# A change to a kernel

A Trainium2 kernel in raw Bass. Each change is traced through the code before it is run; then its result is given, and at the end why.

## The inputs

From the reference program:

~~~python
D_MODEL = 1024
BATCH = 1
SEQ = 256
DEPTH = 1
EPS = 1e-5
ROPE_THETA = 10000.0
GLA_HEADS = 4
GLA_DK = 64
GLA_DV = 128
GLA_GATE_RANK = 16
GLA_GATE_TEMP = 16.0
GLA_CHUNK = 64
GLA_QK = GLA_HEADS * GLA_DK
GLA_V = GLA_HEADS * GLA_DV
DIL_PAIRS = ((128, 1), (512, 4), (2048, 16))
DIL_GROUPS = 3
DIL_HEADS = 4
DIL_HEAD_DIM = 128
DIL_BLOCK = 128
DIL_W = DIL_GROUPS * DIL_HEADS * DIL_HEAD_DIM
DIL_OUT = DIL_HEADS * DIL_HEAD_DIM
N_BRANCHES = 2
MEM_LEN = 256
XATTN_HEADS = 4
XATTN_HEAD_DIM = 128
N_EXPERTS = 32
TOP_K = 4
D_FF = D_MODEL
SWIGLU_ALPHA = 1.702
SWIGLU_LIMIT = 7.0
MOE_BLOCK = 256
IN_SIZES = (GLA_QK, GLA_QK, GLA_V, GLA_V, GLA_GATE_RANK, DIL_W, DIL_W, DIL_W)
D_IN = 2 * GLA_QK + 2 * GLA_V + GLA_GATE_RANK + 3 * DIL_W
kernel_name = "hybrid_gla_dilated_moe_block"
~~~

The reference program's inputs, by name, type and shape:

~~~text
x: float32 [1, 256, 1024]
mem: float32 [1, 256, 1024]
positions: int32 [1, 256]
norm1_g: float32 [1, 1024]
w_in: float32 [1, 1024, 6160]
w_gla_a2: float32 [1, 16, 256]
b_gla_a2: float32 [1, 256]
gla_norm_g: float32 [1, 512]
w_branch_gla: float32 [1, 512, 1024]
w_branch_dil: float32 [1, 512, 1024]
w_branch_gate: float32 [1, 1024, 2048]
b_branch_gate: float32 [1, 2048]
w_mix_out: float32 [1, 1024, 1024]
norm2_g: float32 [1, 1024]
mem_norm_g: float32 [1, 1024]
w_xq: float32 [1, 1024, 512]
w_xkv: float32 [1, 1024, 1024]
w_xo: float32 [1, 512, 1024]
norm3_g: float32 [1, 1024]
w_router: float32 [1, 1024, 32]
b_router: float32 [1, 32]
w_gate: float32 [1, 32, 1024, 1024]
b_gate: float32 [1, 32, 1024]
w_up: float32 [1, 32, 1024, 1024]
b_up: float32 [1, 32, 1024]
w_down: float32 [1, 32, 1024, 1024]
b_down: float32 [1, 32, 1024]
final_norm_g: float32 [1024]
~~~

## The kernel

This version passes the check below. Parts that the changes do not touch are left out, as marked.

~~~python
from collections import namedtuple
from contextlib import ExitStack
import numpy as np
import concourse.bass as bass
from concourse import mybir
F32 = mybir.dt.float32
F16 = mybir.dt.float16
I32 = mybir.dt.int32
U32 = mybir.dt.uint32
ALU = mybir.AluOpType
ACT = mybir.ActivationFunctionType
AX = mybir.AxisListType.X
P = 128
T = 256
TT = T // P
D = 1024
C = D // P
# ... lines 18 to 28 left out
SLOTS = 64
EG = 4
# ... lines 31 to 33 left out
ROUNDS = T // SLOTS
# ... lines 35 to 43 left out
UNIT = 2048
NSLOT = 8
WIDE = 2 * UNIT
# ... lines 47 to 54 left out
HALF = UNIT
# ... lines 56 to 62 left out
for _h in range(0, NH, 2):
# ... lines 64 to 66 left out
    FILLS += [f"pt{_h + _i}{g}" for _i in range(2) for g in range(NG)]
# ... lines 68 to 73 left out
FILLS += ["f_T0", "f_T1", "rt", "f_T2", "f_T3", "rl0", "rl1", "pos", "all"]
SUMS = [f"acc{t}{n}" for t in range(TT) for n in range(2)]
FILLS += SUMS
assert len(set(FILLS)) == len(FILLS)
# ... lines 78 to 81 left out
_N = _TURNED.index("f_T0")
BANK = {f: 4 + SUMS.index(f) if f in SUMS else i % BANKS if i < _N else (i - _N + 2) % 4 for i, f in enumerate(_TURNED)}
BANK["q_g1"] = BANKS - 1
TURN = {f: sum(BANK[e] == BANK[f] for e in FILLS[:i]) for i, f in enumerate(FILLS)}
USES = [sum(BANK[f] == b for f in FILLS) for b in range(BANKS)]
ExpertSems = namedtuple("ExpertSems", [
    "sel_ready", "selG_ready", "gathered", "xg_act", "xg_dve", "selT_full", "selT_act", "selT_dve", "h_full", "hs_act",
    "hs_dve", "T_full", "g_ready", "sg_ready", "act_ready", "y_full", "y_ready", "moe_chain", "lin_chain", "gu_used",
    "gu_half", "dn_used", "group_done", "late_ld"])
def _program(nc, A, out):
    ctx = ExitStack()
    with ctx:
        def sb(name, shape, dt=F32):
            return ctx.enter_context(nc.sbuf_tensor(name, shape, dt))
        def sem(name):
            return ctx.enter_context(nc.semaphore(name))
        ring = sb("ring", [P, NSLOT * WIDE])
        h = sb("h", [P, TT, D])
        reg_a = sb("reg_a", [P, C * T])
        reg_m = sb("reg_m", [P, C * T])
        reg_t = sb("reg_t", [P, C * T])
        reg_g = sb("reg_g", [P, 2 * C * T])
# ... lines 104 to 108 left out
        iota_s = sb("iota_s", [P, SLOTS])
        bT = sb("bT", [P, 2, C, E])
        g3 = sb("g3", [P, C])
        route = sb("route", [P, 3, TT, E])
        st = sb("st", [P, 64])
        nook = sb("nook", [P, UNIT // 2])
# ... lines 115 to 117 left out
        def region(r, at, *shape):
            n = int(np.prod(shape))
            v = r[:, at:at + n]
            if len(shape) == 1:
                return v
            names = "abcdef"[:len(shape)]
            return v.rearrange(f"p ({' '.join(names)}) -> p {' '.join(names)}",
                               **{k: s for k, s in zip(names[1:], shape[1:])})
        tri16, tri_s, ones = (region(nook, i * P, P) for i in range(3))
        w_rt = region(nook, 384, C, E)
        b_rt, fold = region(nook, 640, E), region(nook, 672, E)
        vT = region(nook, 704, 44)
        ssq = region(nook, 748, 4, TT, 4)
        slot = [region(ring, s * WIDE, WIDE) for s in range(NSLOT)]
# ... lines 132 to 136 left out
        S = region(ring, at + 11264, 2, 9 * P)
# ... lines 138 to 147 left out
               .rearrange("p (k n) -> p k n", k=2) for i in range(EARLY)]
        def parts(r, at, chunks):
            return r[:, at:at + chunks * T].bitcast(F16).rearrange("p (k c t) -> p k c t", k=2, c=chunks)
        def paired(u):
            return cut[u % EARLY].rearrange("p k (i c n) -> p k i c n", i=2, c=C)
# ... lines 153 to 159 stand in the diff
        memT = parts(reg_t, 0, C)
        hs = region(reg_t, 0, C, P)
        rtp = region(reg_t, 0, T)
        y = region(reg_t, 1024, 512)
        sel = reg_t[:, 1536:1536 + EG * SLOTS].bitcast(F16).rearrange("p (t n) -> p t n", t=TT)
        xn = region(reg_g, 0, TT, D)
        alr = region(reg_g, 2048, T)
        w2 = region(reg_g, 2304, T)
        trig = region(reg_g, 2688, 3, T)
        lnz = region(reg_g, 3456, TT, T)
        gates = region(reg_g, 0, 2 * C, T)
# ... lines 171 to 177 stand in the diff
        g_sb, sg_sb, l_sb = (region(flat_masks, i * 4 * SLOTS, 4, SLOTS) for i in range(3))
        ogT = parts(reg_o, 0, 4)
        odT = parts(reg_o, 1024, 4)
        oxT = parts(reg_t, 0, 4)
        actT = region(reg_l, 2048, C, SLOTS)
        gateT = region(reg_l, 2560, T)
        extra = (reg_g[:, WIDE // 2:], h[:].rearrange("p t d -> p (t d)"))
# ... lines 185 to 209 left out
        pt = [ctx.enter_context(nc.psum_tensor(f"bank{b}", [P, 512], F32)) for b in range(4)]
        sums = [ctx.enter_context(nc.psum_tensor(f"sums{t}", [P, D], F32)) for t in range(TT)]
        pt += [sums[t][:, n * 512:(n + 1) * 512] for t in range(TT) for n in range(2)]
# ... lines 213 to 217 left out
        f_high, f_low = sem("f_high"), sem("f_low")
# ... lines 219 to 236 left out
        fin_gain, gT_full, gT_done = sem("fin_gain"), sem("gT_full"), sem("gT_done")
        acc_full, fin_ss, fin_ready, stored = sem("acc_full"), sem("fin_ss"), sem("fin_ready"), sem("stored")
        fin_last = sem("fin_last")
        def expert_sems(prefix):
            names = ("sel_ready", "selG_ready", "gathered", "xg_act", "xg_dve", "selT_full", "selT_act", "selT_dve",
# ... lines 242 to 244 left out
            return ExpertSems(late_ld=[sem(f"{prefix}late_ld{s}") for s in range(NSLOT)], **z)
        first_round, more_rounds = expert_sems("a_"), expert_sems("b_")
        def take(eng, name):
            eng.wait_ge(full[BANK[name]], TURN[name] + 1)
            return pt[BANK[name]]
# ... lines 250 to 258 left out
        def bc(ap, n):
            return ap.unsqueeze(2).to_broadcast([ap.shape[0], ap.shape[1], n])
# ... lines 261 to 265 left out
        ORDER = [(0, 0), (1, 0), (0, 1), (1, 1), (2, 0), (2, 1)]
        UPE = len(ORDER)
        SPARE, EXTRA, ANNEX = 2, 8, 14
        HOMES = (SPARE, EXTRA, ANNEX)
        PART = UPE * (EG - 1) + 2
        nook_ld = [sem(f"nook_ld{i}") for i in range(2)]
        FIRST_PIECES = {v: 2 for v in range(NSLOT, NSLOT + UPE)}
        LAST_PIECES = {UPE * (EG - 1) + i: n for i, n in enumerate((2, 2, 2, 2, 2, 4))}
        LAST_PIECES.update({UPE * (EG - 2) + i: 2 for i in (4, 5)})
        SINGLY = UPE * (EG - 2)
        per_group = UPE * EG
# ... lines 277 to 280 left out
        piece_ld = {k: once[i] if i < len(once) else (sem(f"piece_ld{k[0]}_{k[1]}"), 0)
                    for i, k in enumerate(counted)}
        def piece_done(v, i):
            done, already = piece_ld[v, i]
# ... lines 285 to 296 stand in the diff
            if v % 2 or kind in ("first", "more") or is_held(kind, v) or is_held(kind, v + 1) \
                    or (kind == "held" and v == PART) \
                    or (kind == "last" and v >= SINGLY):
                return False
            return slot_of(kind, v) + 1 < NSLOT
        def before(kind, v):
            at = (RING.index(v) if kind == "held" else v) - NSLOT
            return RING[at] if kind == "held" and at >= 0 else at
        ARRIVES, PER_GROUP, landed = {}, {}, [0] * NSLOT
        for n, kind in enumerate(KINDS):
            start = list(landed)
            for v in range(per_group):
                s = slot_of(kind, v)
                if is_held(kind, v) or (kind == "last" and v in LAST_PIECES):
# ... lines 311 to 313 left out
                else:
                    landed[s] += 16 * (FIRST_PIECES.get(v, 1) if kind == "first" else 1)
                ARRIVES.setdefault((kind, v), (s, landed[s], n))
            PER_GROUP[kind] = [b - a for a, b in zip(start, landed)]
        def arrival(kind, v, k):
            if kind == "more":
                s = slot_of(kind, v)
                return more_rounds.late_ld[s], k * (16 * per_group // NSLOT) + 16 * (v // NSLOT + 1)
            s, count, n = ARRIVES[kind, v]
            if kind in ("steady", "later"):
                count = k * PER_GROUP[kind][s] + (count - n * PER_GROUP[kind][s])
            return first_round.late_ld[s], count
        block = ctx.enter_context(nc.Block())
        def expert_groups(eng, body, before_rounds=None, before_round=None, after_rounds=None):
            body(0, 0, first_round, "first")
            with eng.Fori(1, HELD_AT) as n:
                body(n, n, first_round, "steady")
            body(HELD_AT, HELD_AT, first_round, "held")
            with eng.Fori(HELD_AT + 1, ROUNDS_AT) as n:
                body(n, n, first_round, "later")
# ... lines 334 to 346 left out
            with eng.Fori(ROUNDS_AT, GROUPS - 1) as n:
                body(n, n, first_round, "later")
            body(GROUPS - 1, GROUPS - 1, first_round, "last")
        @block.sync
        def _(sp):
            xt_src = A["x"][0].rearrange("(t p) d -> p t d", p=P)
            for t in range(TT):
                sp.dma_start(h[:, t, :], xt_src[:, t, :]).then_inc(ld_x[t], 16)
            def columns(v, e, o, n):
                m, q = ORDER[v % UPE]
# ... lines 357 to 359 left out
            def load_pair(kind, v, e):
                s = slot_of(kind, v)
                sp.dma_start(ring[:, s * WIDE:(s + 2) * WIDE], columns(v, e, 0, 2 * WIDE).rearrange("e p n -> p (e n)"))\
                    .then_inc(first_round.late_ld[s], 16)
            def load(kind, v, e, piece=0, count=1):
                s = slot_of(kind, v)
                done = (more_rounds if kind == "more" else first_round).late_ld[s]
                n = WIDE // count
                o = piece * n
                if kind == "last" and v in LAST_PIECES:
                    done, _ = piece_done(v, piece)
                sp.dma_start(slot[s][:, o:o + n], columns(v, e, o, n).rearrange("e p n -> p (e n)")).then_inc(done, 16)
            def held(v, home, o, n, done):
                e = HELD_AT * EG + v // UPE
                sp.dma_start(home, columns(v, e, o, n).rearrange("e p n -> p (e n)")).then_inc(done, 16)
            def unit_left(v, e0, z):
                m, q = ORDER[v % UPE]
                e = v // UPE
                if m < 2:
                    sp.wait_ge((z.gu_half, z.h_full)[m], 2 * e0 + (2 * e + q + 1))
                else:
                    sp.wait_ge((z.dn_used, z.y_full)[q], e0 + (e + 1))
            def dense_left(i):
                u = max(u for u in range(len(HALVES)) if u % EARLY == i % EARLY)
                if i < EARLY:
                    sp.wait_ge(w_low, u + 1)
                else:
                    take(sp, LAST_FILL[HALVES[u]])
            first = [0]
            def first_unit():
                v = first[0]
                i = slot_of("first", v) - 1
                if v == 0:
                    take(sp, "pv1")
# ... lines 394 to 396 left out
                load("first", v, v // UPE)
                first[0] += 1
            def extra_half(i):
                n = WIDE // 2
                held(EXTRA, extra[i], i * n, n, extra_ld[i])
            for u, name in enumerate(HALVES):
                if u >= EARLY:
                    sp.wait_ge(w_low, u - EARLY + 1)
                o = 0
                if u == 0:
                    o = AHEAD
                    sp.dma_start(raw[0][:, 0:o], A["w_dense"][0, :, 0:o]).then_inc(ld_ahead, 16)
                sp.dma_start(raw[u % EARLY][:, o:], A["w_dense"][u, :, o:]).then_inc(half_ld[u % EARLY], 16)
                if u % 2 == 0 and u // 2 - EARLY in range(ANNEX_PIECES):
                    n = WIDE // ANNEX_PIECES
                    o = (u // 2 - EARLY) * n
                    held(ANNEX, annex[:, o:o + n], o, n, annex_ld)
                if name == "xo0":
                    take(sp, "bd3")
                    held(SPARE, spare[:, 0:WIDE // 2], 0, WIDE // 2, spare_ld)
                if u >= HALVES.index("gla1") and (u - HALVES.index("gla1")) % 2 == 0 and first[0] < NSLOT - EARLY:
                    first_unit()
            per = UPE * EG
            first_unit()
            take(sp, "xs3")
            held(SPARE, spare[:, WIDE // 2:], WIDE // 2, WIDE // 2, spare_ld)
            take(sp, "xt1")
            held(PART, nooks[0], 0, UNIT // 2, nook_ld[0])
            take(sp, "xpv1")
# ... lines 426 to 431 stand in the diff
            for name in SUMS:
                emptied(sp, name)
            extra_half(1)
            def reused(v, chunks, done, count):
                for piece, (used, at) in enumerate(((first_round.gu_used, chunks), (done, count))):
                    sp.wait_ge(used, at)
                    load("first", v, v // UPE, piece, FIRST_PIECES[v])
            reused(8, 1, first_round.gu_half, 1)
            reused(9, 2, first_round.h_full, 1)
            reused(10, 3, first_round.gu_half, 2)
            reused(11, 4, first_round.h_full, 2)
            reused(12, 5, first_round.dn_used, 1)
            reused(13, 6, first_round.y_full, 1)
            for v in range(14, per):
                unit_left(v - NSLOT, 0, first_round)
# ... lines 447 to 453 stand in the diff
                    if wide(kind, v):
                        slot_left(v)
                        slot_left(v + 1)
                        load_pair(kind, v, n * EG + v // UPE)
                    elif not (v % 2 and wide(kind, v - 1)):
# ... lines 459 to 465 stand in the diff
            with sp.Fori(1, HELD_AT) as n:
                body(n, "steady")
            body(HELD_AT, "held")
            with sp.Fori(HELD_AT + 1, ROUNDS_AT) as n:
                body(n, "later")
            sp.wait_ge(over_ready, 1)
            more = sp.value_load(over[0:1, 0:1], min_val=0, max_val=1)
            with sp.If(more > 0):
                with sp.Fori(0, ROUNDS - 1) as r:
                    with sp.Fori(0, GROUPS) as n:
                        sp.wait_ge(more_rounds.group_done, r * GROUPS + n + 1)
                        for v in range(per):
                            if v >= NSLOT:
                                unit_left(v - NSLOT, (r * GROUPS + n) * EG, more_rounds)
                            load("more", v, n * EG + v // UPE)
                sp.wait_ge(more_rounds.group_done, (ROUNDS - 1) * GROUPS + 1)
                sp.nop()
            with sp.Fori(ROUNDS_AT, GROUPS - 1) as n:
                body(n, "later")
            body(GROUPS - 1, "last")
            for t in range(TT):
                sp.wait_ge(fin_last, t + 1)
                sp.dma_start(out[0, t * P:(t + 1) * P, 512:], out_sb[:, t, 512:]).then_inc(stored, 16)
            sp.wait_ge(stored, 16 * 2 * TT)
        @block.gpsimd
        def _(pool):
# ... lines 492 to 514 left out
            pool.iota(iota_s[:], pattern=[[1, SLOTS]], base=1, channel_multiplier=0,
# ... lines 516 to 522 left out
            pool.dma_start(g3[:], A["norm3_g"]).then_inc(ld_route, 16)
# ... lines 524 to 537 left out
            pool.wait_ge(first_round.h_full, 2 * (EG * HELD_AT + SPARE // UPE) + 2)
# ... lines 539 to 544 left out
        def _(act):
            link = chain(act, act_chain)
            act.dma_start(vT[:], A["vecs"]).then_inc(ld_vecs, 16)
            def copy(dst, src):
                return act.activation(dst, src, ACT.Copy)
            def unscaled(dst, src):
                return act.activation(dst, src, ACT.Copy, scale=1 / WS)
# ... lines 552 to 554 left out
            def cut_ahead(name, ahead=2):
                while halves[0] < min(HALVES.index(name) + ahead + 1, len(HALVES)):
# ... lines 557 to 561 left out
                    act.activation(cut[u % EARLY][:, 0, :], raw[u % EARLY], ACT.Copy, scale=WS).then_inc(w_high, 1)
            def high(dst, src, scale):
                act.activation(dst, src, ACT.Copy, scale=scale).then_inc(x_high, 1)
# ... lines 565 to 568 left out
            def squares(norm, src, junk, t, part, n):
                act.activation(junk[:, t, part * n:(part + 1) * n], src[:, t, part * n:(part + 1) * n], ACT.Square,
                               accum_out=ssq[:, norm, t, part:part + 1]).then_inc(norm_ss, 1)
# ... lines 572 to 575 left out
            act.activation(cut[0][:, 0, 0:AHEAD], raw[0][:, 0:AHEAD], ACT.Copy, scale=WS).then_inc(ahead_act, 1)
# ... lines 577 to 583 left out
            act.activation(w_alr16[:, 0], w_alr, ACT.Copy, scale=WS).then_inc(alr_cut, 1)
# ... lines 585 to 594 left out
            act.activation(alr, b[:, 0:T], ACT.Identity, scale=1 / WS, bias=ident[:, 0:1]).then_inc(free_bank("alr"), 1)
# ... lines 596 to 601 left out
            for a in range(2):
                cut_ahead(f"r_g{a}")
                b = take(act, f"r_g{a}")
                act.activation(sr[:, :, a * 256:(a + 1) * 256], two_tiles(b), ACT.Tanh, scale=0.5 / WS)\
# ... lines 606 to 613 left out
            link(act.activation(lnz, lnz, ACT.Exp, scale=-1.0))
# ... lines 615 to 622 left out
            for fc in range(2):
                for t in range(TT):
                    if not (fc and t):
                        cut_ahead(f"k_d{fc}{t}")
                    for i in range(NSUB):
# ... lines 628 to 630 left out
                        act.activation(kS[:, fc, t, i, 0:(i + 1) * SUB], B[:, fc, t * P:t * P + (i + 1) * SUB],
                                       ACT.Exp, scale=-1.0, bias=B[:, fc, a0 + SUB // 2:a0 + SUB // 2 + 1])
                act.activation(kX[:, fc, :], B[:, fc, 0:P], ACT.Exp, scale=-1.0, bias=B[:, fc, P - 1:P])
# ... lines 634 to 653 left out
            def softmax_exp(hd):
                act.wait_ge(s_ready, hd + 1)
                for t, (c0, c1) in enumerate(((0, 3 * P), (3 * P, 9 * P))):
                    act.activation(S[:, hd % 2, c0:c1], S[:, hd % 2, c0:c1], ACT.Exp, scale=ATT_SCALE,
                                   bias=st[:, 36 + 2 * (hd % 2) + t:37 + 2 * (hd % 2) + t],
                                   accum_out=st[:, 40 + 2 * (hd % 2) + t:41 + 2 * (hd % 2) + t]).then_inc(s_exp, 1)
            def probs_T(hd):
                for g in range(NG):
                    b = take(act, f"pt{hd}{g}")
                    copy(PT[:, hd % 2, g, 0, :], b[:, 0:3 * P]).then_inc(p_high, 1)
            def branch_gates(q):
                cut_ahead(f"eg{q}")
                b = take(act, f"eg{q}")
                for i in range(2):
                    c = 2 * q + i
                    ins = act.activation(gates[:, c, :], b[:, i * T:(i + 1) * T], ACT.Tanh, scale=0.5 / WS,
# ... lines 670 to 728 left out
            def x_exp(hd):
                act.wait_ge(xs_max, hd + 1)
                b = pt[BANK[f"xs{hd}"]]
                for t in range(TT):
                    act.activation(xP[:, hd, t, :], b[:, t * M:(t + 1) * M], ACT.Exp, scale=ATT_SCALE,
# ... lines 734 to 755 left out
            def routed_T(q):
                b = take(act, f"f_T{q}")
                for i in range(2):
                    c = 2 * q + i
                    ins = act.activation(fT[:, c, :], b[:, i * T:(i + 1) * T], ACT.Copy, scale=g3[:, c:c + 1])
# ... lines 761 to 773 left out
            for part in range(2):
                cc = slice(4 * part, 4 * part + 4)
                for t in range(TT):
                    act.activation(f16[:, 0, t, cc], h[:, t, :].rearrange("p (c n) -> p c n", c=C)[:, cc], ACT.Copy,
                                   scale=st[:, 6 + t:7 + t]).then_inc(f_high, 1)
# ... lines 779 to 784 left out
            b = take(act, "all")
            act.activation(totals, b[:, 0:E], ACT.Relu, scale=0.5 / SLOTS, bias=neg_half[:, 0:1],
                           accum_out=st[:, 60:61]).then_inc(free_bank("all"), 1)
            residual(1, 0)
# ... lines 789 to 801 stand in the diff
                        copy(gateT[0:E, :], pt[3][0:E, 0:T]).then_inc(gT_done, 1)
                    act.wait_ge(z.h_full, k * 2 * EG + (2 * j + 1))
                    copy(hs[:, 0:4].rearrange("p c q -> p (c q)"), pt[0][:]).then_inc(z.hs_act, 1)
                    if j == 0:
                        act.wait_ge(z.selT_full, 2 * k + 1)
                        copy(selT[:, 0:2].rearrange("p e t s -> p (e t s)"), pt[2][:]).then_inc(z.selT_act, 1)
                    for i in range(2):
# ... lines 809 to 814 stand in the diff
            for t in range(TT):
                act.wait_ge(acc_full, 2 * t + 2)
                if t:
                    act.wait_ge(fin_gain, 1)
                act.activation(xn[:, t, :], sums[t][:], ACT.Square, accum_out=st[:, 56 + t:57 + t]).then_inc(fin_ss, 1)
            for t in range(TT):
# ... lines 821 to 823 left out
                act.activation(o, o, ACT.Copy, scale=st[:, 56 + t:57 + t]).then_inc(fin_ready, 1)
# ... lines 825 to 828 left out
        def _(dve):
# ... lines 830 to 838 left out
            def cut_ahead(name, ahead=2):
                while halves[0] < min(HALVES.index(name) + ahead + 1, len(HALVES)):
# ... lines 841 to 845 left out
            def low(dst, src, scale, hi):
                highs[0] += 1
                dve.wait_ge(x_high, highs[0])
                return dve.scalar_tensor_tensor(dst, src, scale, hi, ALU.mult, ALU.subtract)
# ... lines 850 to 870 left out
            def x_squares(t):
                dve.wait_ge(ld_x[t], 16)
                link(dve.tensor_tensor_reduce(out=xn[:, t, D // 2:], in0=h[:, t, D // 2:], in1=h[:, t, D // 2:], scale=1.0,
# ... lines 874 to 939 left out
            def rotary(name, dst, before):
                if before:
                    emptied(dve, before)
# ... lines 943 to 952 left out
            before = None
            for g in range(NG):
                for a in range(2):
                    rotary(f"q_d{g}{a}", qr[:, 2 * g + a], before)
                    before = f"q_d{g}{a}"
# ... lines 958 to 976 left out
            def rotary_keys(g, before):
                for a in range(2):
                    rotary(f"k_d{g}{a}", kr[:, 2 * g + a], before)
                    before = f"k_d{g}{a}"
                return before
            before = rotary_keys(0, before)
            before = rotary_keys(1, before)
# ... lines 984 to 1029 left out
            def scores(hd):
# ... lines 1031 to 1043 left out
                dve.tensor_tensor_reduce(out=S[:, i, 7 * P:9 * P], in0=b[:, 0:2 * P], in1=maskf[:, 4 * P:6 * P],
                                         scale=1.0, scalar=-3e38, op0=ALU.add, op1=ALU.max,
# ... lines 1046 to 1057 left out
            def probs_T(hd):
                for g in range(NG):
                    b = take(dve, f"pt{hd}{g}")
                    dve.wait_ge(p_high, NG * hd + g + 1)
                    dve.tensor_tensor(PT[:, hd % 2, g, 1, :], b[:, 0:3 * P], PT[:, hd % 2, g, 0, :], ALU.subtract)\
                        .then_inc(free_bank(f"pt{hd}{g}"), 1)
# ... lines 1064 to 1150 left out
            def routed_T(q):
                b = take(dve, f"f_T{q}")
                dve.tensor_tensor(fT[:, 2 * q:2 * q + 2, :], b[:].rearrange("p (a b) -> p a b", a=2),
                                  bc(g3[:, 2 * q:2 * q + 2], T), ALU.mult).then_inc(free_bank(f"f_T{q}"), 1)
# ... lines 1155 to 1162 left out
            def f_low_part(part, t):
                cc = slice(4 * part, 4 * part + 4)
                dve.wait_ge(f_high, TT * part + t + 1)
                hh = h[:, t, :].rearrange("p (c n) -> p c n", c=C)
                dve.scalar_tensor_tensor(f16[:, 1, t, cc], hh[:, cc], st[:, 6 + t:7 + t], f16[:, 0, t, cc],
                                         ALU.mult, ALU.subtract).then_inc(f_low, 1)
# ... lines 1169 to 1200 left out
            def gates_and_lows():
# ... lines 1202 to 1207 left out
                dve.tensor_tensor(gate, gate, bc(st[:, 54:56], E), ALU.mult).then_inc(gate_ready, 1)
            def body(n, k, z, kind):
                first, last = kind == "first", kind == "last"
# ... lines 1211 to 1215 left out
                for t in range(TT):
                    ins = dve.tensor_tensor(sel[:, t, :].rearrange("p (e s) -> p e s", e=EG),
                                            bc(place[:, t, bass.ds(n * EG, EG)], SLOTS), mid(iota_s[:], EG),
                                            ALU.is_equal)
                ins.then_inc(z.sel_ready, 1)
                if first:
# ... lines 1222 to 1232 stand in the diff
                    dve.wait_ge(z.group_done, n)
                for q in range(2):
                    for t in range(TT):
                        s4 = sel[:, t, :].rearrange("p (e s) -> p e s", e=EG)[:, 2 * q:2 * q + 2]
                        ins = dve.tensor_tensor(
                            selG[q][:, t], s4.unsqueeze(2).to_broadcast([P, EG // 2, 2, SLOTS]),
# ... lines 1239 to 1245 stand in the diff
                        dve.wait_ge(z.h_full, k * 2 * EG + (2 * j + 2))
                        dve.tensor_copy(hs[:, 4:8].rearrange("p c q -> p (c q)"), pt[1][:]).then_inc(z.hs_dve, 1)
                    for i in range(2):
                        if i:
                            hidden()
                        if i and j == 0:
                            dve.wait_ge(z.selT_full, 2 * k + 2)
                            dve.tensor_copy(selT[:, 2:4].rearrange("p e t s -> p (e t s)"), pt[3][:])\
                                .then_inc(z.selT_dve, 1)
                        cc = slice(4 * i, 4 * i + 4)
                        up = pt[i][:].rearrange("p (c b s) -> p b c s", c=4, b=2)
                        bias = [bT[:, b, cc, bass.ds(e, 1)].to_broadcast([P, 4, SLOTS]) for b in range(2)]
# ... lines 1258 to 1262 left out
                        link2(dve.tensor_scalar(l_sb, l_sb, LIMIT, -LIMIT, ALU.min, ALU.max))
                        dve.scalar_tensor_tensor(l_sb, l_sb, 1.0, g_sb,
                                                 ALU.add, ALU.mult).then_inc(z.lin_chain, 1)
                        dve.wait_ge(z.lin_chain, k * 2 * EG + (2 * j + i + 1))
# ... lines 1267 to 1272 stand in the diff
                dve.tensor_scalar(place, place, -float(SLOTS), None, ALU.add).then_inc(round_chain, 1)
                dve.wait_ge(round_chain, r + 2)
                dve.memset(st[:, 62:63], 0.0)
            def after_rounds():
                dve.tensor_scalar(place, place, float(SLOTS * (ROUNDS - 1)), None, ALU.add).then_inc(round_chain, 1)
# ... lines 1278 to 1280 left out
            def gained(t, i):
                dve.tensor_tensor(out_sb[:, t, i * 512:(i + 1) * 512], pt[4 + 2 * t + i][:],
# ... lines 1283 to 1294 left out
            for t in range(TT):
                dve.wait_ge(root_done, roots[0] - 1 + t)
                dve.scalar_tensor_tensor(out_sb[:, t, 512:], pt[5 + 2 * t][:], st[:, 56 + t:57 + t], gfin[:, 512:],
                                         ALU.mult, ALU.mult).then_inc(fin_last, 1)
        @block.tensor
        def _(pe):
            mm = pe.matmul
            def fill(name):
                if TURN[name]:
                    pe.wait_ge(free[BANK[name]], TURN[name])
                return pt[BANK[name]]
            def filled(ins, name):
                ins.then_inc(full[BANK[name]], 1)
            def weights(name):
                u = HALVES.index(name)
# ... lines 1310 to 1313 left out
            def feature_major(name, w, rhs, nk, col=0, chunk_ready=None):
                b = fill(name)
                for i in range(2):
                    o = col + i * P
                    for c in range(nk):
                        if chunk_ready and i == 0:
                            chunk_ready(c)
                        for k, (pw, px) in enumerate(PASSES):
                            ins = mm(b[:, i * T:(i + 1) * T], w[:, pw, c, o:o + P], rhs[:, px, c, :],
# ... lines 1323 to 1332 left out
            def token_major(name, w, lhs, nk, tiles, n, chunk_ready=None):
                b = fill(name)
                for i, t in enumerate(tiles):
                    for c in range(nk):
                        if chunk_ready and i == 0:
                            chunk_ready(c)
                        for k, (pw, px) in enumerate(PASSES):
                            ins = mm(b[:, i * n:(i + 1) * n], lhs[:, px, c, t * P:(t + 1) * P], w[:, pw, c, 0:n],
# ... lines 1341 to 1352 left out
            for _ in range(WARM):
                pe.transpose(pt[BANKS - 1][:, 0:P], ident[:], ident[:])
# ... lines 1355 to 1362 left out
            def highs_first(outs, w, cols, before):
                for k, (pw, px) in enumerate(PASSES):
                    for c in range(C):
                        before(k, c)
                        for b, o in zip(outs, cols):
                            ins = mm(b, w[:, pw, c, o:o + P], aT[:, px, c, :], start=(k == 0 and c == 0),
# ... lines 1369 to 1372 left out
            def cut_of(name):
                return cut[HALVES.index(name) % EARLY].rearrange("p k (c n) -> p k c n", n=width(name))
# ... lines 1375 to 1396 left out
            for i in range(2):
                for k, (pw, px) in enumerate(PASSES):
                    for j in range(4):
                        ins = mm(b[32 * j:32 * j + 32, 0:T], w_alr16[:, pw, 4 * i + j, :], aT[:, px, 4 * i + j, :],
# ... lines 1401 to 1407 left out
            for t in range(TT):
                ins = mm(b[:, t * T:(t + 1) * T], alr[:, t * P:(t + 1) * P], w2, start=True, stop=True)
            filled(ins, "lg")
            def rotary_halves(name):
                pe.wait_ge(w_low, HALVES.index(name) + 1)
                w = paired(HALVES.index(name))
                b = fill(name)
                for i in range(2):
                    for c in range(C):
                        for k, (pw, px) in enumerate(PASSES):
                            ins = mm(b[:, i * T:(i + 1) * T], w[:, pw, i, c, :], aT[:, px, c, :],
# ... lines 1419 to 1425 left out
            for fc in range(2):
                for t in range(TT):
                    ins = mm(b[:, fc * T + t * P:fc * T + (t + 1) * P], la[:, t, fc * P:(fc + 1) * P], tri16[:],
# ... lines 1429 to 1462 left out
            def dil_scores(a):
                def both(name, tiles):
                    heads = [(fill(f"s{2 * a + i}{name}"), slice(64 * i, 64 * i + 64)) for i in range(2)]
                    o = 0
                    for g, t in tiles:
                        n = (t + 1) * P
                        for j in range(2):
                            last = [mm(b[:, o:o + n], qr[hp, 2 * g + a, j, t * P:(t + 1) * P], kr[hp, 2 * g + a, j, 0:n],
# ... lines 1471 to 1477 left out
            def dil_transposes(hd):
                pe.wait_ge(s_prob, hd + 1)
                for g in range(NG):
                    b = fill(f"pt{hd}{g}")
                    for i, c0 in enumerate((g * P, 3 * P + g * T, 3 * P + g * T + P)):
                        ins = pe.transpose(b[:, i * P:(i + 1) * P], S[:, hd % 2, c0:c0 + P], ident[:])
                    filled(ins, f"pt{hd}{g}")
            def dil_out(a):
                b = fill(f"pv{a}")
                for i in range(2):
                    hd = 2 * a + i
                    for g in range(NG):
                        emptied(pe, f"pt{hd}{g}")
                        for pv, pp in PASSES:
                            mm(b[:, i * T:(i + 1) * T], vd[:, pv, 0, g * 512 + hd * P:g * 512 + (hd + 1) * P],
                               PT[:, i, g, pp, 0:T], start=(g == 0 and pv + pp == 0), stop=False)
                    for g in range(NG):
                        for k, (pv, pp) in enumerate(PASSES):
                            ins = mm(b[:, i * T + P:(i + 1) * T], vd[:, pv, 1, g * 512 + hd * P:g * 512 + (hd + 1) * P],
# ... lines 1497 to 1547 left out
            def x_scores(hd):
                emptied(pe, f"xq{hd // 2}")
                b = fill(f"xs{hd}")
                for t in range(TT):
                    ins = mm(b[:, t * M:(t + 1) * M], xq[:, hd, t * P:(t + 1) * P], xk[:, hd, :], start=True,
# ... lines 1553 to 1562 left out
            def x_out(a):
                b = fill(f"xpv{a}")
                for i in range(2):
                    hd = 2 * a + i
                    emptied(pe, f"xt{hd}")
                    for s in range(2):
                        ins = mm(b[:, i * T:(i + 1) * T], xv[:, s, hd * P:(hd + 1) * P], xPT[:, hd, s, :],
# ... lines 1570 to 1603 left out
            for c in range(4):
                if c % 2 == 0:
                    emptied(pe, f"f_T{c // 2}")
                ins = mm(rt[32 * c:32 * c + 32, 0:T], w_rt[:, c, :], fT[:, c, :], start=True, stop=True)
# ... lines 1608 to 1612 left out
            for t in range(TT):
                mm(rl[t][:, 0:E], rtp[:, t * P:(t + 1) * P], fold[:], start=True, stop=False)
            for c in range(4, C):
                if c % 2 == 0:
                    emptied(pe, f"f_T{c // 2}")
                for t in range(TT):
                    ins = mm(rl[t][:, 0:E], fT[:, c, t * P:(t + 1) * P], w_rt[:, c, :], start=False, stop=(c == C - 1))
                    if c == C - 1:
                        filled(ins, f"rl{t}")
            acc = [[pt[4 + 2 * t + n] for n in range(2)] for t in range(TT)]
            pe.wait_ge(f_high, 1)
            wide = f16[:, 0, 0, 0:4, :].rearrange("p c n -> p (c n)")
            def awake(n):
                emptied(pe, "rl1")
                for _ in range(n):
                    mm(rl[1][:], f16[:, 0, 0, 0, :], wide, start=True, stop=True)
            for name in SUMS:
                filled(mm(fill(name)[:], f16[:, 0, 0, 0, :], wide, start=True, stop=False), name)
# ... lines 1631 to 1633 left out
            mm(b[:, 0:TT * E], tri_s[:], mask.rearrange("p a b -> p (a b)"), start=True, stop=False)
            filled(mm(b[:, E:2 * E], ones[:], mask[:, 0, :], start=False, stop=True), "pos")
            b = fill("all")
            mm(b[:, 0:E], ones[:], mask[:, 0, :], start=True, stop=False)
            filled(mm(b[:, 0:E], ones[:], mask[:, 1, :], start=False, stop=True), "all")
            awake(3)
            def gates_T():
                pe.wait_ge(gate_ready, 2)
                for t in range(TT):
                    ins = pe.transpose(pt[3][0:E, t * P:(t + 1) * P], gate[:, t, :], ident[:])
# ... lines 1644 to 1646 left out
            pe.wait_ge(f_low, TT)
            def down_biases():
                pe.wait_ge(ld_late, 16 * 2)
                for t in range(TT):
                    for n in range(2):
                        mm(acc[t][n][:], gateT[0:E, t * P:(t + 1) * P], b_dn[0:E, n * 512:(n + 1) * 512],
                           start=False, stop=False)
# ... lines 1654 to 1670 stand in the diff
                        for nh in range(2):
                            rows_h = slice(64 * nh, 64 * nh + 64)
                            ins = mm(acc[t][nh][:], selT[rows_h, j, t, :], y[rows_h, :], start=False,
                                     stop=last and j == EG - 1)
                            if last and j == EG - 1:
                                ins.then_inc(acc_full, 1)
                    return ins
                def scatter_matrices(q):
                    pe.wait_ge(z.selG_ready, 2 * k + (q + 1))
                    for i in range(2):
                        for t in range(TT):
                            o = (i * TT + t) * P
                            ins = pe.transpose(pt[2 + q][:, o:o + P],
                                               selG[q][:, t, i].rearrange("p a s -> p (a s)"), ident[:])
                    ins.then_inc(z.selT_full, 1)
                def between(j, i):
                    if j == 0:
                        scatter_matrices(i)
# ... lines 1689 to 1698 stand in the diff
                            pe.wait_ge(extra_ld[c // 2], 16)
                        return extra[c // 2].rearrange("p (c n) -> p c n", c=2)[:, c % 2]
                    if is_held(kind, v):
                        home, done, count = {ANNEX: (annex, annex_ld, 16 * ANNEX_PIECES), SPARE: (spare, spare_ld, 32)}[v]
                        if c == 0:
                            pe.wait_ge(done, count)
                        return home.rearrange("p (c n) -> p c n", c=4)[:, c]
                    pieces = (LAST_PIECES if last else {}).get(v, 1)
                    i = c * pieces // 4
                    if c == i * 4 // pieces:
                        pe.wait_ge(*(piece_done(v, i) if pieces > 1 else arrival(kind, v, k)))
# ... lines 1710 to 1727 stand in the diff
                    for c in range(4):
                        ins = pe.transpose(pt[i][:, c * P:(c + 1) * P], hs[:, 4 * i + c, :], ident[:])
                    ins.then_inc(z.T_full, 1)
                def down(j, i, v):
                    pe.wait_ge(z.act_ready, k * 2 * EG + (2 * j + i + 1))
                    for c in range(4):
                        w = loaded(v, c)
                        for nh in range(2):
                            ins = mm(pt[2][64 * nh:64 * nh + 64, :], actT[:, 4 * i + c, :],
                                     w[:, nh * 512:(nh + 1) * 512], start=(i == 0 and c == 0), stop=(i == 1 and c == 3))
# ... lines 1738 to 1745 stand in the diff
                        gates_T()
                        for name in SUMS:
                            emptied(pe, name)
                    if kind == "held" and j == EG - 1:
                        pe.wait_ge(gT_done, 1)
                        down_biases()
                    if last and j == EG - 1:
                        scatter(j - 1)
                    for i in range(2):
                        gate_up(j, i, v + 2 * i)
                        between(j, i)
                        hidden_T(j, i)
                    if j == 0:
# ... lines 1759 to 1764 stand in the diff
                    ins.then_inc(z.group_done, 1)
            def before_rounds():
                mm(pt[0][0:64, 0:64], ident[:, 0:64], ident[:, 0:64], start=True, stop=True)\
                    .then_inc(more_rounds.group_done, 1)
# ... lines 1769 to 1771 left out
def _dense_units(inputs):
# ... lines 1773 to 1779 left out
    for name in HALVES:
# ... lines 1781 to 1785 left out
        elif name[1:3] == "_d":
            u = columns(w_in, dil_at + ("qkv".index(name[0]) * NG + int(name[3])) * 512 + 256 * a, 256)
# ... lines 1788 to 1835 left out
~~~

## The check

Each version is built for the chip and then run in the instruction-level simulator with its race detector on. The run must end, and the outputs must be finite and agree with the reference within bounds. A version can fail by a data race, a semaphore race, a deadlock, NaN or inf, wrong values, a read of memory that it has not written, or a refusal by the build. The simulator fills memory that was never written with NaN and refuses most reads of bytes that still belong to an earlier tile. The race detector takes semaphore waits and drains, with what follows from them, as order. Queue order serves between TensorE's matmuls and transposes, except in the row-tile case below; on another engine it does not order a compute instruction's write after an earlier compute instruction's read, whatever the distance. It also counts as data races, when nothing orders them, two engines on one PSUM bank and 32-partition quadrant, reads included; two matmuls from different row tiles of one tiling mode into one bank and quadrant; and two Pool instructions in which different Q7 cores both read or both write the same 16 partitions, the cores being counted from each operand's start partition. A wait on an engine's compute instruction covers its earlier compute instructions. Most reads of SBUF or PSUM bytes last written under another tensor's name are refused, padding included.

## Change 1, to the kernel above

~~~diff
--- before.py
+++ after.py
@@ -153,7 +153,7 @@
         aT = parts(reg_a, 0, C)
         fT = region(reg_a, 0, C, T)
         f16 = reg_m[:].bitcast(F16).rearrange("p (k t c n) -> p k t c n", k=2, t=TT, c=C)
-        xg = region(reg_a, 0, C, T)
+        xg = region(reg_a, 0, C, 2 * SLOTS)
         memx = region(reg_m, 0, TT, D)
         mergedT = parts(reg_m, 0, C)
         out_sb = region(reg_m, 0, TT, D)
@@ -171,7 +171,7 @@
         xP = region(reg_g, 0, NH, TT, M)
         xPT = region(reg_g, 2048, NH, 2, T)
         selG = (region(reg_l, 2048, TT, EG // 2, 2, SLOTS), region(reg_t, 1024, TT, EG // 2, 2, SLOTS))
-        nooks = (reg_g[:, 0:UNIT // 2], nook[:])
+        nooks = (reg_g[:, 0:UNIT // 2], nook[:], reg_a[:, UNIT // 2:])
         junk = [[region(r, 1024 + t * 512, 512) for t in range(TT)] for r in (reg_t, reg_g)]
         selT = region(reg_g, 1024, EG, TT, P)
         flat_masks = masks[:].rearrange("p m s -> p (m s)")
@@ -285,12 +285,18 @@
             return done, already + 16
         KINDS = ["first"] + ["steady"] * (HELD_AT - 1) + ["held"] + ["later"] * (GROUPS - HELD_AT - 2) + ["last"]
         assert len(KINDS) == GROUPS
+        SKIP_AFTER = 15
+        PASSED = "passed"
         RING = [v for v in range(per_group) if v not in HOMES]
+        RING.insert(RING.index(SKIP_AFTER) + 1, PASSED)
+        assert len(RING) - RING.index(PASSED) > NSLOT and (per_group - len(RING)) % 2 == 0
         assert max(HOMES) < per_group - NSLOT
         def is_held(kind, v):
             return kind == "held" and v in HOMES
         def shift_of(kind, v):
-            return sum(u < v for u in HOMES) if kind == "held" else len(HOMES) if kind in ("later", "last") else 0
+            if kind == "held":
+                return sum(u < v for u in HOMES) - (v > SKIP_AFTER)
+            return per_group - len(RING) if kind in ("later", "last") else 0
         def slot_of(kind, v):
             return (v - shift_of(kind, v) + FIRST_SLOT) % NSLOT
         def wide(kind, v):
@@ -426,6 +432,8 @@
             extra_half(0)
             first_unit()
             first_unit()
+            take(sp, "rl1")
+            held(PART, nooks[2], 2 * (UNIT // 2), UNIT // 2, nook_ld[0])
             take(sp, "all")
             held(PART, nooks[1], UNIT // 2, UNIT // 2, nook_ld[1])
             sp.wait_ge(f_low, 2 * TT)
@@ -447,7 +455,8 @@
                 load("first", v, v // UPE)
             def body(n, kind):
                 def slot_left(v):
-                    unit_left(before(kind, v), n * EG, first_round)
+                    if before(kind, v) != PASSED:
+                        unit_left(before(kind, v), n * EG, first_round)
                 for v in range(per):
                     if is_held(kind, v):
                         continue
@@ -459,7 +468,7 @@
                         slot_left(v)
                         count = LAST_PIECES.get(v, 1) if kind == "last" else 1
                         if kind == "held" and v == PART:
-                            load(kind, v, n * EG + v // UPE, 1, 2)
+                            load(kind, v, n * EG + v // UPE, 3, 4)
                             continue
                         for piece in range(count):
                             load(kind, v, n * EG + v // UPE, piece, count)
@@ -789,13 +798,15 @@
             residual(1, 1)
             def body(n, k, z, kind):
                 first, last = kind == "first", kind == "last"
-                for q in (0, 2):
-                    act.wait_ge(z.gathered, 4 * k + (q + 1))
+                def chunks_in(s, q):
+                    act.wait_ge(z.gathered, 8 * k + (4 * s + 2 * q + 1))
                     for i in range(2):
-                        c = 2 * q + i
-                        ins = act.activation(xg[:, c, :], pt[2][:, i * T:(i + 1) * T], ACT.Copy,
+                        c = 4 * q + i
+                        ins = act.activation(xg[:, c, :], pt[3 if s else 2 + q][:, i * P:(i + 1) * P], ACT.Copy,
                                              scale=g3[:, c:c + 1])
                     ins.then_inc(z.xg_act, 1)
+                chunks_in(0, 0)
+                chunks_in(0, 1)
                 for j in range(EG):
                     if first and j == 1:
                         act.wait_ge(gT_full, 1)
@@ -809,6 +820,9 @@
                         act.wait_ge(z.g_ready, k * 2 * EG + (2 * j + i + 1))
                         act.activation(sg_sb, g_sb, ACT.Sigmoid,
                                        scale=ALPHA).then_inc(z.sg_ready, 1)
+                    if j == 1:
+                        chunks_in(1, 0)
+                        chunks_in(1, 1)
                     act.wait_ge(z.y_full, k * EG + (j + 1))
                     copy(y, pt[2][:]).then_inc(z.y_ready, 1)
             expert_groups(act, body)
@@ -1222,11 +1236,13 @@
                     gates_and_lows()
                     dve.wait_ge(gate_ready, 2)
                 dve.wait_ge(z.sel_ready, k + 1)
-                def chunks_in(q):
-                    dve.wait_ge(z.gathered, 4 * k + (q + 1))
-                    dve.tensor_tensor(xg[:, 2 * q:2 * q + 2, :], pt[3][:].rearrange("p (a b) -> p a b", a=2),
-                                      bc(g3[:, 2 * q:2 * q + 2], T), ALU.mult).then_inc(z.xg_dve, 1)
-                chunks_in(1)
+                def chunks_in(s, q):
+                    c = 4 * q + 2
+                    dve.wait_ge(z.gathered, 8 * k + (4 * s + 2 * q + 2))
+                    dve.tensor_tensor(xg[:, c:c + 2, :],
+                                      pt[3 if s else 2 + q][:, 2 * P:].rearrange("p (a b) -> p a b", a=2),
+                                      bc(g3[:, c:c + 2], 2 * SLOTS), ALU.mult).then_inc(z.xg_dve, 1)
+                chunks_in(0, 0)
                 if kind == "more":
                     dve.wait_ge(z.group_done, k + 1)
                 elif not first:
@@ -1239,7 +1255,7 @@
                             gate[:, t, bass.ds(n * EG + 2 * q, EG // 2)].unsqueeze(2).unsqueeze(3)
                             .to_broadcast([P, EG // 2, 2, SLOTS]), ALU.mult)
                     ins.then_inc(z.selG_ready, 1)
-                chunks_in(3)
+                chunks_in(0, 1)
                 for j in range(EG):
                     e = n * EG + j
                     def hidden():
@@ -1267,6 +1283,9 @@
                         dve.wait_ge(z.sg_ready, k * 2 * EG + (2 * j + i + 1))
                         dve.tensor_tensor(actT[:, cc, :], l_sb, sg_sb, ALU.mult)\
                             .then_inc(z.act_ready, 1)
+                    if j == 1:
+                        chunks_in(1, 0)
+                        chunks_in(1, 1)
                 assert count[0] == LINKS, count[0]
             def before_round(r):
                 dve.wait_ge(round_chain, r + 1)
@@ -1654,17 +1673,22 @@
             def body(n, k, z, kind):
                 first, last = kind == "first", kind == "last"
                 pe.wait_ge(z.sel_ready, k + 1)
-                def gather(q):
-                    if q >= 2:
-                        pe.wait_ge((z.xg_act, z.xg_dve)[q - 2], 2 * k + 1)
-                        if first:
-                            pe.wait_ge(f_low, 2 * TT)
-                    for i in range(2):
+                def gather(s, q):
+                    if s and q:
+                        pe.wait_ge(z.xg_act, 4 * k + 3)
+                        pe.wait_ge(z.xg_dve, 4 * k + 3)
+                    if s and not q and first:
+                        pe.wait_ge(gT_done, 1)
+                    if first and q and not s:
+                        pe.wait_ge(f_low, 2 * TT)
+                    for i in range(4):
                         for t in range(TT):
                             for part in range(2):
-                                ins = mm(pt[2 + q % 2][:, i * T:(i + 1) * T], f16[:, part, t, 2 * q + i, :],
-                                         sel[:, t, :], start=(t == 0 and part == 0), stop=(t == TT - 1 and part == 1))
-                    ins.then_inc(z.gathered, 1)
+                                ins = mm(pt[3 if s else 2 + q][:, i * P:(i + 1) * P], f16[:, part, t, 4 * q + i, :],
+                                         sel[:, t, s * P:(s + 1) * P], start=(t == 0 and part == 0),
+                                         stop=(t == TT - 1 and part == 1))
+                        if i % 2:
+                            ins.then_inc(z.gathered, 1)
                 def scatter(j, tiles=range(TT)):
                     pe.wait_ge(z.y_ready, k * EG + (j + 1))
                     for t in tiles:
@@ -1689,10 +1713,10 @@
                     elif not (last and j == EG - 1):
                         scatter(j - 1, (i,))
                 def loaded(v, c):
-                    if kind == "held" and v == PART and c < 2:
-                        pe.wait_ge(nook_ld[c], 16)
+                    if kind == "held" and v == PART and c < 3:
+                        pe.wait_ge(*((nook_ld[0], 32), (nook_ld[1], 16))[c % 2])
                         return nooks[c]
-                    if kind == "held" and v == PART and c == 2:
+                    if kind == "held" and v == PART:
                         pe.wait_ge(*arrival(kind, v, k))
                     if is_held(kind, v) and v == EXTRA:
                         if c % 2 == 0:
@@ -1710,18 +1734,18 @@
                     return slot[slot_of(kind, v)].rearrange("p (c n) -> p c n", c=4)[:, c]
                 def gate_up(j, nh, v):
                     for c in range(C):
-                        if j == 0 and nh == 0 and c % 2 == 0:
-                            pe.wait_ge((z.xg_act, z.xg_dve)[c // 2 % 2], 2 * k + (c // 4 + 1))
+                        if j % 2 == 0 and nh == 0 and c % 2 == 0:
+                            pe.wait_ge((z.xg_act, z.xg_dve)[c // 2 % 2], 4 * k + (j + c // 4 + 1))
                         w = loaded(v + c // 4, c % 4)
                         for i, col in enumerate((0, 64)):
-                            ins = mm(pt[nh][col:col + 64, :], xg[:, c, j * SLOTS:(j + 1) * SLOTS],
+                            ins = mm(pt[nh][col:col + 64, :], xg[:, c, j % 2 * SLOTS:(j % 2 + 1) * SLOTS],
                                      w[:, i * 512:(i + 1) * 512], start=(c == 0), stop=(c == C - 1))
                         if c == 3:
                             ins.then_inc(z.gu_half, 1)
                         if first and j == 0 and c in (1, 5):
                             ins.then_inc(z.gu_used, 1)
-                        if j == 0 and nh == 0 and c in (1, 3):
-                            gather(2 + c // 2)
+                        if j == 0 and nh == 0 and c == 1:
+                            gather(0, 1)
                     ins.then_inc(z.h_full, 1)
                 def hidden_T(j, i):
                     pe.wait_ge((z.hs_act, z.hs_dve)[i], k * EG + (j + 1))
@@ -1738,8 +1762,7 @@
                         if first and j == 0 and c == 1:
                             ins.then_inc(z.gu_used, 1)
                     ins.then_inc((z.dn_used, z.y_full)[i], 1)
-                gather(0)
-                gather(1)
+                gather(0, 0)
                 for j in range(EG):
                     v = UPE * j
                     if first and j == 1:
@@ -1759,6 +1782,8 @@
                         pe.wait_ge(z.selT_act, k + 1)
                         pe.wait_ge(z.selT_dve, k + 1)
                     for i in range(2):
+                        if j == 1:
+                            gather(1, i)
                         down(j, i, v + 4 + i)
                 ins = scatter(EG - 1)
                 if not last:
~~~

### Trace

1. Hunks in order.
- `xg` shrinks from [P,8,256] to [P,8,128]: `reg_a[:, 0:1024]`.
- `nooks[2] = reg_a[:, 1024:]`, new home for a weight quarter.
- `RING` gains `PASSED` after unit 15; `shift_of` changes.
- SP: new DMA into `nooks[2]` after `take(sp, "rl1")`, counting on `nook_ld[0]`.
- SP `slot_left` skips the wait for `PASSED`; PART loads piece 3 of 4.
- ACT `chunks_in(s, q)`: reads bank 2+q (s=0) or 3 (s=1), columns 0:256; waits `gathered` 8k+4s+2q+1.
- DVE `chunks_in(s, q)`: same bank, columns 256:512; waits 8k+4s+2q+2.
- PE `gather(s, q)`: four chunks into one bank, `gathered` incremented after i=1 and i=3.
- PE `loaded`: `nook_ld[0]` 32, `nook_ld[1]` 16; `gate_up` waits 4k+...; `gather(1, i)` placed before `down(1, i)`.

2. Ring arithmetic. per_group = 24, HOMES = (2, 8, 14), so RING has 21+1 = 22 entries. Entries 0,1,3,4,5,6,7,9,10,11,12,13,15 take indices 0..12, PASSED index 13. The assert reads 22−13 = 9 > 8 and (24−22)%2 = 0; it holds. In "held", v=15 has shift 3 (position 12), v=16 has shift 2 (position 14), v=23 position 21: positions equal RING indices. "later" has shift 2, v=0 at position −2 ≡ 22 mod 8, the next after 21. Slots are continuous.

3. Is the skipped wait safe? `before("held", v) == PASSED` at index 21, v=23. Its slot last held index 5, unit 6. Unit 22 (index 20) waited on SP for unit 15 (`h_full` for e=2, q=1) just before, and PE passed unit 6 earlier in queue order. In "later", v=0 waits `before = −8`, which maps to unit 16 of the previous group, index 14, and 22−8 = 14 matches. Pair loads: in "held", (22,23) is wide only if the slots are adjacent; both have shift 2. Pair (14,15) is excluded by `is_held`. Nothing breaks here.

4. PART = 20. `nooks[c]` hold columns c·1024; piece 3 of 4 is slot columns 3072:4096, read at c=3 after `arrival`. `nook_ld[0]` receives two DMAs, 32 in total, and PE waits 32 for c=0 and c=2, so the wait is met only by both. `nooks[2]` overwrites `fT` chunks 4..7; their last printed readers are the router matmuls, the last of which fills `rl1`; `take(sp, "rl1")` waits on that fill. `xg` no longer reaches these bytes. The name is `reg_a` throughout. Closed by `take(sp, "rl1")`.

5. Semaphore counts per group: `gathered` 4 gathers × 2 = 8; `xg_act` and `xg_dve` 4 each. `gate_up` j=0 waits 4k+1 at c=0,2 and 4k+2 at c=4,6; j=2 waits 4k+3, 4k+4. These match (0,0),(0,1),(1,0),(1,1). `gather(0,1)` is issued at c=1, ahead of the c=4 wait. `gather(1,0)` precedes `down(1,0)`, which waits `act_ready` from DVE issued before DVE's `chunks_in(1,0)`; `gather(1,1)` waits 4k+3 from both, which need only `gathered` 8k+5, 8k+6. ACT reaches `chunks_in(1,0)` after its sigmoids of j=1, which depend on `g_ready` following `hidden_T(1, ·)`, earlier on PE. No cycle appears.

6. Who is on bank 2 during `gather(0,0)`, k=0? PE runs
`mm(pt[3 if s else 2 + q][:, i * P:(i + 1) * P], ...)` for i=0..3, with s=0, q=0 all into `pt[2]`, all 128 partitions. After i=1 `gathered` becomes 1. ACT has `act.wait_ge(z.gathered, 8 * k + (4 * s + 2 * q + 1))` = 1 and then reads `pt[2][:, 0:128]` and `pt[2][:, 128:256]`. PE carries straight on with i=2, 3, eight matmuls writing `pt[2][:, 256:512]`. No PE wait stands between i=1 and i=2; all waits of `gather` precede the loop. ACT's wait on value 1 covers only the matmuls through i=1. So ACT's read and PE's writes of i=2, 3 are unordered in both directions, on one bank (a [P,512] fp32 tensor is exactly 2 KiB) and all four quadrants. The Trainium skill, "PSUM — Partial Sum Buffer", states that two engines on one bank and quadrant collide even at disjoint columns; the check counts this as a data race. In the passing version each increment followed the whole fill of a bank, and ACT had bank 2 while DVE had bank 3.

7. ACT against DVE on the same bank. DVE waits `gathered` ≥ 2 and reads `pt[2][:, 256:512]`. Nothing orders it with ACT's reads of columns 0:256: DVE waits `sel_ready`, `gate_ready`, `gathered`, none raised by ACT's `chunks_in`; ACT waits no `xg_dve`. The same page counts a ScalarE read with a VectorE read on one bank and quadrant as a collision. This is a second unordered pair, repeated on bank 3 for (0,1), (1,0), (1,1) and in every group. Could an omitted line add such a wait? The two `chunks_in` bodies and `gather` are printed in full in the diff, and they hold none.

8. Accumulation bits: each i opens with `start=True` and closes before the next, so clearing bank bits harms no open group. Values would be right apart from the collisions.

9. Remaining places. `xg` overwrite at s=1 against `gate_up(1, ·)` reads: the wait on `gathered` 8k+5 is on a later PE instruction and covers them. `gather(1,0)` into `pt[3]` against DVE's `selT` copy: PE waited `selT_dve` k+1 at j=0; against `gateT` copy in "first": `gT_done` 1. `scatter_matrices(0)` into `pt[2]` follows `gate_up(0,0)`, which waited both engines up to 4k+2. `sel` is now read at j=1; DVE rewrites it in the next group after its `act_ready` work for j=3, which followed waits on later PE instructions. `y` occupies `reg_t` 1024:1536, `sel` 1536:1792, disjoint. `f16` is read until j=1 of the last group; `out_sb` writes come later, their waits partly left out. Slices `sel[:, t, 0:128]` and `[128:256]` lie within 256 columns; operands are legal.

10. Weighing. The asserts hold, counts agree, no deadlock arises and the `nooks[2]` DMA is ordered. The first fault met is at `gather(0,0)` of the first group: ACT reads bank 2 after `gathered` = 1 while PE still writes bank 2, with the ACT/DVE read pair on the same bank next. Both lack any ordering on every schedule, so the detector is expected to report a PSUM bank conflict.

Verdict before the run: it fails with a data race (chance of passing: 3 in 100).

### Result

The version failed with a data race.

~~~text
PsumBankConflict: PSUM bank conflict (core 0): Activation READ(bank2) and the earlier PE WRITE(bank2) both use PSUM bank 2, partitions 0-31, and nothing orders them: the earlier instruction is PE instruction #2669 and engine Activation is only synchronized with PE instructions through #2661.
Prior Instruction I-6677 :  PE Matmult out=[dt.float32@bank2_set+384:[[512, 128], [1, 128]]] in=[dt.float16@reg_t_set+3328:[[4096, 128], [1, 128]], dt.float16@reg_m_set+3456:[[4096, 128], [1, 128]]] start_tensor_calc=False stop_tensor_calc=True tile_size=(128, 128) tile_position=(0, 0)  update:S[a_gathered]++1
Current Instruction I-1231 : ACT Activation wait:S[a_gathered]>=1 out=[dt.float32@reg_a_set:[[2048, 128], [1, 128]]] in=[dt.float32@bank2_set:[[512, 128], [1, 128]], 0, dt.float32@g3_set:[[8, 128], [1, 1]], 0] func=ActivationFunctionType.Copy 
~~~

## Trying a fix

Step 6 found this fault: ACT's wait `S[a_gathered]>=1` covers PE only through #2661, while PE #2669 writes bank 2 from column 384. Step 7's ACT/DVE pair is the same slip, so a repair must give each filled bank to one engine at a time.

~~~diff
--- before.py
+++ after.py
@@ -799,13 +799,11 @@
             def body(n, k, z, kind):
                 first, last = kind == "first", kind == "last"
-                def chunks_in(s, q):
-                    act.wait_ge(z.gathered, 8 * k + (4 * s + 2 * q + 1))
-                    for i in range(2):
-                        c = 4 * q + i
-                        ins = act.activation(xg[:, c, :], pt[3 if s else 2 + q][:, i * P:(i + 1) * P], ACT.Copy,
+                def chunks_in(s):
+                    act.wait_ge(z.gathered, 4 * k + (2 * s + 1))
+                    for c in range(4):
+                        ins = act.activation(xg[:, c, :], pt[2 + s][:, c * P:(c + 1) * P], ACT.Copy,
                                              scale=g3[:, c:c + 1])
                     ins.then_inc(z.xg_act, 1)
-                chunks_in(0, 0)
-                chunks_in(0, 1)
+                chunks_in(0)
                 for j in range(EG):
                     if first and j == 1:
@@ -822,6 +820,5 @@
                                        scale=ALPHA).then_inc(z.sg_ready, 1)
                     if j == 1:
-                        chunks_in(1, 0)
-                        chunks_in(1, 1)
+                        chunks_in(1)
                     act.wait_ge(z.y_full, k * EG + (j + 1))
                     copy(y, pt[2][:]).then_inc(z.y_ready, 1)
@@ -1237,11 +1234,9 @@
                     dve.wait_ge(gate_ready, 2)
                 dve.wait_ge(z.sel_ready, k + 1)
-                def chunks_in(s, q):
-                    c = 4 * q + 2
-                    dve.wait_ge(z.gathered, 8 * k + (4 * s + 2 * q + 2))
-                    dve.tensor_tensor(xg[:, c:c + 2, :],
-                                      pt[3 if s else 2 + q][:, 2 * P:].rearrange("p (a b) -> p a b", a=2),
-                                      bc(g3[:, c:c + 2], 2 * SLOTS), ALU.mult).then_inc(z.xg_dve, 1)
-                chunks_in(0, 0)
+                def chunks_in(s):
+                    dve.wait_ge(z.gathered, 4 * k + (2 * s + 2))
+                    dve.tensor_tensor(xg[:, 4:8, :], pt[3][:].rearrange("p (a b) -> p a b", a=4),
+                                      bc(g3[:, 4:8], 2 * SLOTS), ALU.mult).then_inc(z.xg_dve, 1)
+                dve.wait_ge(z.gathered, 4 * k + 1)
                 if kind == "more":
                     dve.wait_ge(z.group_done, k + 1)
@@ -1256,5 +1251,5 @@
                             .to_broadcast([P, EG // 2, 2, SLOTS]), ALU.mult)
                     ins.then_inc(z.selG_ready, 1)
-                chunks_in(0, 1)
+                chunks_in(0)
                 for j in range(EG):
                     e = n * EG + j
@@ -1285,6 +1280,5 @@
                             .then_inc(z.act_ready, 1)
                     if j == 1:
-                        chunks_in(1, 0)
-                        chunks_in(1, 1)
+                        chunks_in(1)
                 assert count[0] == LINKS, count[0]
             def before_round(r):
@@ -1676,6 +1670,5 @@
                 def gather(s, q):
                     if s and q:
-                        pe.wait_ge(z.xg_act, 4 * k + 3)
-                        pe.wait_ge(z.xg_dve, 4 * k + 3)
+                        pe.wait_ge(z.xg_act, 2 * k + 2)
                     if s and not q and first:
                         pe.wait_ge(gT_done, 1)
@@ -1688,6 +1681,5 @@
                                          sel[:, t, s * P:(s + 1) * P], start=(t == 0 and part == 0),
                                          stop=(t == TT - 1 and part == 1))
-                        if i % 2:
-                            ins.then_inc(z.gathered, 1)
+                    ins.then_inc(z.gathered, 1)
                 def scatter(j, tiles=range(TT)):
                     pe.wait_ge(z.y_ready, k * EG + (j + 1))
@@ -1735,6 +1727,6 @@
                 def gate_up(j, nh, v):
                     for c in range(C):
-                        if j % 2 == 0 and nh == 0 and c % 2 == 0:
-                            pe.wait_ge((z.xg_act, z.xg_dve)[c // 2 % 2], 4 * k + (j + c // 4 + 1))
+                        if j % 2 == 0 and nh == 0 and c % 4 == 0:
+                            pe.wait_ge((z.xg_act, z.xg_dve)[c // 4], 2 * k + (j // 2 + 1))
                         w = loaded(v + c // 4, c % 4)
                         for i, col in enumerate((0, 64)):
~~~

Each gather now fills its bank before one increment, and a single engine empties it: ACT chunks 0 to 3, DVE chunks 4 to 7. On bank 3, `gather(1, 1)` waits for ACT before refilling it for DVE. The counts become four for `gathered` and two each for `xg_act` and `xg_dve` per group, with no cycle found. The main risk is a hidden conflict of `nooks[2]` with a left-out user of `reg_a`; the counts look sound. Chance of passing: 82 in 100.

The patched version passed the check.

The pass confirms that one increment per filled bank, and one reader per fill, order PE, ACT and DVE in the simulator; the patched version was not run on a chip. It cures the fault and keeps the two-expert gathers. It gives up ACT's start after two chunks, and DVE's first `chunks_in` now follows `selG`. The added `dve.wait_ge(z.gathered, 4 * k + 1)` was not tested alone, so its need is unproven.

## Why change 1 failed

The rule is in the Trainium skill, "PSUM — Partial Sum Buffer": two engines may not use one bank and quadrant unordered, even at disjoint columns. By that page a chip is harmed when the accesses overlap: `PSUM_COLLISION`, status 1004, mostly wrong reads (not run). Before the change, `gathered` rose only after a bank's whole fill, with ACT on `pt[2]` and DVE on `pt[3]`.

The trace in hindsight. The trace's forecast was right, and step 6 decided it. The ACT/DVE pair of step 7 follows from the code, but the run stopped first and does not show it; the patched version lacks it. The patch does not touch the `RING`, `PASSED` and `nooks[2]` lines of steps 2 to 4, and it passes, which supports those steps, for the simulator only. Step 4 ("last printed readers") and step 9 (`out_sb` waits) rested partly on left-out lines and said so.

To carry over. When a change packs several matmul outputs into one PSUM bank, check that the increment a reader waits on comes after the last matmul into that bank and quadrant, or that the matmuls which follow it there wait until the reader is done. Check also that two reading engines do not share the bank unordered, whatever their columns.
